# A change to a kernel

A Trainium2 kernel in raw Bass. Each change is traced through the code before it is run; then its result is given, and at the end why.

## The inputs

From the reference program:

~~~python
D_MODEL = 2048
BATCH = 1
SEQ = 256
DEPTH = 1
MEM_LEN = 256
EPS = 1e-6
POOL_WINDOWS = (2, 4, 8, 16)
POOL_GROUP_DIM = D_MODEL // 8
POOL_DIM = POOL_GROUP_DIM * len(POOL_WINDOWS)
HGRN_DK = 128
HGRN_DV = 128
HGRN_HEADS = D_MODEL // 256
HGRN_DIM = HGRN_HEADS * HGRN_DK
MIX_DIM = POOL_DIM + HGRN_DIM
IN_DIM = POOL_DIM + 4 * HGRN_DIM
CHUNK = 64
XATTN_HEADS = 4
XATTN_HEAD_DIM = D_MODEL // XATTN_HEADS
N_GROUPS = 4
EXPERTS_PER_GROUP = 4
N_EXPERTS = N_GROUPS * EXPERTS_PER_GROUP
TOP_K_INNER = 2
D_EXPERT = D_MODEL // 4
DEPTH_2 = 2
GRID_W = 64
D_MIX = D_MODEL
N_MIXERS = 4
D_GROUP = D_MIX // N_MIXERS
HEAD_DIM = 64
N_NA_HEADS = D_GROUP // HEAD_DIM
N_RET_HEADS = D_GROUP // HEAD_DIM
N_FFT_GROUPS = 4
FFT_GROUP_DIM = D_GROUP // N_FFT_GROUPS
NA_KH_MAX = 8
NA_KW = 16
RET_CHUNK = 128
CONV_WIDTH = 31
ROPE_BASE = 10000.0
N_IN_PIECES = 13
D_IN = N_IN_PIECES * D_GROUP
_drawn_inputs = setup_inputs
def setup_inputs(seed=0):
    out = dict(first_inputs(seed))
    for name, value in second_inputs(seed + 1).items():
        if name != "x":
            out[name + "_2"] = value
    return out
def setup_inputs(seed=0):
    import zlib
    import numpy as np
    out = dict(_drawn_inputs(seed))
    spreads = {}
    factors = {'norm_mix': 2.734,
     'pool_scale': 3.293,
     'hgrn_norm': 3.107,
     'norm_xattn': 4.638,
     'norm_mem': 8.0,
     'norm_ffn': 3.586,
     'norm_g_2': 8.0,
     'b_ada_2': 6.231,
     'na_rel_bias_2': 8.0,
     'conv_b_2': 8.0,
     'conv_ln_g_2': 8.0,
     'conv_ln_b_2': 8.0,
     'final_g_2': 5.522}
    for name, (base, spread) in spreads.items():
        noise = np.random.default_rng([zlib.crc32(name.encode()), seed]).standard_normal(out[name].shape)
        drawn = base * np.exp(spread * noise) if base else spread * noise
        out[name] = __import__('jax').numpy.asarray(drawn.astype(out[name].dtype))
    for name, factor in factors.items():
        out[name] = (out[name] * factor).astype(out[name].dtype)
    return out
~~~

## The kernel

This version passes the check below. Parts that the changes do not touch are left out, as marked.

~~~python
from contextlib import ExitStack
import numpy as np
import concourse.bass as bass
from concourse import mybir
F32 = mybir.dt.float32
F16 = mybir.dt.float16
I32 = mybir.dt.int32
ALU = mybir.AluOpType
ACT = mybir.ActivationFunctionType
AX = mybir.AxisListType
P = 128
T = 256
TT = T // P
D = 2048
KC = D // P
EPS = 1e-6
W_SCALE = 256.0
BLK = 2048
# ... lines 19 to 24 left out
SUB = 32
HALF = SUB // 2
NCH = T // SUB
X_HEADS = 4
X_DH = D // X_HEADS
GROUPS, PER_GROUP = 4, 4
N_EXP = GROUPS * PER_GROUP
D_EXP = 512
# ... lines 33 to 39 stand in the diff
PIECES = 13
Z_ORDER = [10, 11, 2, 3, 4, 6, 7, 8, 0, 5, 12, 1, 9]
FFT_AFTER, PW_AFTER = 45, 48
Z_UNITS = (7, 8, 10, 11)
# ... lines 44 to 49 left out
DH = 64
NEG = -1.0e30
def constants():
    p, t = np.arange(P), np.arange(T)
# ... lines 54 to 106 left out
    at, count = {}, [0]
# ... lines 108 to 139 left out
def build(nc, A, table, const_at, columns, router, out):
    ctx = ExitStack()
    with ctx:
        def sb(name, shape, dt=F32):
            return ctx.enter_context(nc.sbuf_tensor(name, shape, dt))
        sems = {}
        def S(name):
            if name not in sems:
                sems[name] = ctx.enter_context(nc.semaphore(name))
            return sems[name]
# ... lines 150 to 164 left out
        Z = sb("Z", [P, 52, T])
        Y = sb("Y", [P, KC, T])
        W = sb("W", [P, 4 * BLK])
        w0, w1, w2, w3 = (W[:, k * BLK:(k + 1) * BLK] for k in range(4))
        CT = sb("CT", [P, table.shape[1]])
        h_rows_hi = H[:, 0:BLK].bitcast(F16).rearrange("p (a d) -> p a d", a=TT)
        h_rows_lo = H[:, BLK:2 * BLK].bitcast(F16).rearrange("p (a d) -> p a d", a=TT)
        SM = sb("SM", [P, 64])
        Zf, Yf = Z[:, :, :].rearrange("p c t -> p (c t)"), Y[:, :, :].rearrange("p c t -> p (c t)")
        zh, zl = (Zf[:, k * 6144:k * 6144 + BLK].bitcast(F16).rearrange("p (c t) -> p c t", t=T) for k in range(2))
        qh, ql = (Zf[:, (32 + 8 * k) * T:(40 + 8 * k) * T].bitcast(F16).rearrange("p (c t) -> p c t", t=T) for k in range(2))
        yh, yl = (Yf[:, k * BLK:(k + 1) * BLK].bitcast(F16).rearrange("p (c t) -> p c t", t=T) for k in range(2))
        v_in = Zf[:, 40 * T:48 * T].rearrange("p (a n) -> p a n", a=TT)
        Vs = Zf[:, 16 * T:32 * T].rearrange("p (a d) -> p a d", a=TT)
        raw_rows = Zf[:, 32 * T:48 * T].rearrange("p (a d) -> p a d", a=TT)
        pair_sq = [Z[:, 48 + 2 * k:50 + 2 * k, :] for k in range(2)]
        pair_x = [Z[:, 2 * k:2 * k + 2, :] for k in range(2)]
        two_var, two_root, two_inv = SM[:, 48:52], SM[:, 52:56], SM[:, 56:60]
# ... lines 183 to 195 stand in the diff
        PC = sb("PC", [P, N_ROWS])
        ones = sb("ones", [P, P])
        eps = sb("eps", [P, 1])
        NS = sb("NS", [P, 3, T])
        ssum, nstd, rstd = NS[:, 0, :], NS[:, 1, :], NS[:, 2, :]
# ... lines 201 to 207 stand in the diff
        NAS = sb("NAS", [P, 32])
        CMB = sb("CMB", [P, TT * N_EXP])
        W2 = W[:, 0:BLK].bitcast(F16).rearrange("p (c t) -> p c t", t=T), W[:, BLK:2 * BLK].bitcast(F16).rearrange("p (c t) -> p c t", t=T)
        mh, ml = W2
        na_bias = W[:, 0:2 * BLK].rearrange("p (q h k) -> p q h k", q=TT, k=T)
        nv = w3[:, 1024:2048].rearrange("p (a n) -> p a n", a=TT)
        rv = Zf[:, 44 * T:48 * T].rearrange("p (a n) -> p a n", a=TT)
        CU = Y[:, :, :].rearrange("p c t -> p (c t)")[:, 0:4 * (T + TAPS - 1)].rearrange("p (c t) -> p c t", c=4)
        ca, csq = Y[:, 12:16, :], Y[:, 8:12, :]
        RO = Y[:, 5:7, :]
        GB = ctx.enter_context(nc.psum_tensor("GB", [P, 4, 512], F32))
        MB = ctx.enter_context(nc.psum_tensor("MB", [P, 4, 512], F32))
# ... lines 220 to 239 stand in the diff
        ident = const("ident")
        row_at, n = {}, 0
        for name, k in ROWS:
            row_at[name] = n
# ... lines 244 to 248 left out
        at = places()
        uses = bank_uses()
        Zn = Z[:, 32:48, :]
        ADA = w2.rearrange("p (a n) -> p a n", n=ADA_N)
        SUMS = w3.rearrange("p (a n) -> p a n", n=ADA_N)
        plan = ada_plan()
        INV = 1.0 / W_SCALE
# ... lines 256 to 383 left out
        def _(gp):
# ... lines 385 to 391 left out
            gp.memset(w3, 0.0).then_inc(S("bd_zeros"), 1)
# ... lines 393 to 403 left out
            def pooled(g):
# ... lines 405 to 410 left out
                gp.tensor_tensor(Y[:, 2 * g:2 * g + 2, :], tr, u[:, 2 * g:2 * g + 2, :], ALU.subtract).then_inc(S("pooled"), 1)
# ... lines 412 to 427 left out
            gp.dma_start(slot_index, A["slot_index"]).then_inc(S("index_in"), 16)
# ... lines 429 to 432 left out
        def _(act):
            def split(ph, j, i=0):
# ... lines 435 to 444 left out
                act.activation(w, raw[:, b % RAW, :], ACT.Copy, scale=W_SCALE).then_inc(hi_done, 1)
# ... lines 446 to 471 left out
            act.activation(SM[:, 24:40], col("c_2", 0, 16), ACT.Silu).then_inc(S("c_silu"), 1)
# ... lines 473 to 475 left out
            def evict_in(i, u):
                done(act, "w_in", 4 * i + 2 * u + 1)
                c = 4 * IN_ORDER[i] + 2 * u
                if c // 8 == 3:
                    act.activation(v_in[:, :, T * (c - 24) // 2:T * (c - 24) // 2 + T], GB[:, u, :].rearrange("p (a n) -> p a n", a=TT),
                                   ACT.Copy, scale=INV).then_inc(bank_free[u], 1)
                    return
                f = ACT.Sigmoid if c // 8 == 2 else ACT.Silu if c // 8 in (1, 4) else ACT.Copy
                act.activation(Z[:, c:c + 2, :], GB[:, u, :].rearrange("p (c t) -> p c t", t=T), f, scale=INV).then_inc(bank_free[u], 1)
            def bounds():
                act.wait_ge(S("lb_diff"), 1)
                act.activation(SM[:, 8:16], SM[:, 0:8], ACT.Sigmoid).then_inc(S("lb"), 1)
                act.activation(SM[:, 16:24], SM[:, 0:8], ACT.Sigmoid, scale=-1.0).then_inc(S("lb"), 1)
# ... lines 489 to 493 left out
            def logits_exp():
                act.wait_ge(S("lg_dve"), 1)
                act.activation(LG[:, 64:96], LG[:, 32:64], ACT.Exp, scale=-1.0).then_inc(S("lg_act"), 1)
            def exp_queries():
                act.wait_ge(S("exponents"), 1)
                act.wait_ge(ada_used[1], ADA_STEPS // 2)
                act.activation(w2, F, ACT.Exp).then_inc(S("exp_q"), 1)
            def exp_keys():
                act.wait_ge(S("exp_q"), 1)
                act.activation(F, F, ACT.Exp, scale=-1.0).then_inc(S("exp_k"), 1)
# ... lines 504 to 510 left out
            def key_rows(a):
                for g in (2 * a, 2 * a + 1):
                    act.wait_ge(S("rows_tr"), g + 1)
                    act.activation(w0[:, g * 512:g * 512 + 512], MB[:, 2 + g % 2, :], ACT.Copy).then_inc(S("rows_copied"), 1)
# ... lines 515 to 517 left out
            def out_rows(a):
                act.wait_ge(S("o_done"), a + 1)
                act.activation(O[:, a], MB[:, 0:2, :].rearrange("p b (h n) -> p (b h) n", n=P), ACT.Copy).then_inc(S("o_copied"), 1)
# ... lines 521 to 525 left out
            def out_root(a):
# ... lines 527 to 530 left out
                act.activation(R_O[a], ms.rearrange("p b n -> p (b n)"), ACT.Ln, bias=eps[:, :], scale=1.0 / P).then_inc(S("o_std"), 1)
                act.wait_ge(S("o_std"), 2 * a + 1)
                act.activation(R_O[a], R_O[a], ACT.Exp, scale=-0.5).then_inc(S("o_std"), 1)
# ... lines 534 to 538 left out
            def hgrn_hi(g):
                act.wait_ge(S("hgrn_y"), g - 1)
                act.activation(zh[:, 4 * g:4 * g + 4, :], Y[:, 4 * g:4 * g + 4, :], ACT.Copy).then_inc(S("mix_hi"), 1)
# ... lines 542 to 588 left out
            def parts(k, g, dst, src):
                act.wait_ge(S("norm_h"), 4 * k + g + 5)
                act.activation(dst[:, 4 * g:4 * g + 4, :], src[:, 4 * g:4 * g + 4, :], ACT.Copy).then_inc(S("norm_hi"), 1)
            def evict_to(ph, i, u):
                done(act, ph, 4 * i + 2 * u + 1)
                if ph == "wv":
                    n = T * (2 * i + u)
                    act.activation(Vs[:, :, n:n + T], GB[:, u, :].rearrange("p (a n) -> p a n", a=TT), ACT.Copy, scale=INV).then_inc(bank_free[u], 1)
                    return
                c = 4 * i + 2 * u + 16 * (ph == "wq")
                act.activation(Z[:, c:c + 2, :], GB[:, u, :].rearrange("p (c t) -> p c t", t=T), ACT.Copy, scale=INV).then_inc(bank_free[u], 1)
            def x_exps(h):
                act.wait_ge(S("x_max"), h + 1)
                for a in range(TT):
                    act.activation(x_p[:, h, a, :], MB[:, h % 2, a * T:a * T + T], ACT.Exp, bias=NAS[:, 4 * h + a:4 * h + a + 1],
                                   scale=X_DH ** -0.5, accum_out=NAS[:, 4 * h + 2 + a:4 * h + 3 + a]).then_inc(S("x_exp"), 1)
            def x_turned(h):
                act.wait_ge(S("x_ptr"), h + 1)
                act.activation(x_pt[:, h], MB[:, 2, :].rearrange("p (a k) -> p a k", k=T), ACT.Copy).then_inc(S("x_pt"), 1)
            def x_his(h, b):
                act.wait_ge(S("x_o"), 2 * h + b + 1)
                c = 4 * h + 2 * b
                act.activation(yh[:, c:c + 2, :], MB[:, b, :].rearrange("p (a k) -> p a k", k=T), ACT.Copy).then_inc(S("x_hi"), 1)
# ... lines 612 to 678 left out
            def pair_rows(p):
                act.wait_ge(S("p_tr"), p + 1)
                act.activation(raw_rows[:, :, T * p:T * p + T], MB[:, 2 + p % 2, :].rearrange("p (a n) -> p a n", a=TT), ACT.Copy).then_inc(S("p_rows"), 1)
            def rows_hi(q):
                act.wait_ge(S("p_rows"), 2 * q + 2)
                for a in range(TT):
                    act.activation(h_rows_hi[:, a, 512 * q:512 * q + 512], raw_rows[:, a, 512 * q:512 * q + 512], ACT.Copy,
                                   scale=r_inv[:, a:a + 1]).then_inc(S("rows_hi"), 1)
# ... lines 687 to 705 left out
                rows_hi(q)
            split("moe", 2)
            split("moe", 3)
            def gather_hi(c):
# ... lines 710 to 729 stand in the diff
            gather_hi(1)
            for n in range(MOE_STEPS):
                f, last = n // 8, n % 8 == 7
                for part in range(2):
# ... lines 734 to 740 left out
                    if n < GATE_UP:
                        if ending and f % 2 == 0:
                            for k in range(TILES):
# ... lines 744 to 777 left out
            for l in range(LAYERS):
                normed_hi(16 + 8 * l, Y, shift=lambda c: MOD[:, l, c:c + 1])
                ph = f"z{l}"
                def evict(i, u):
                    done(act, ph, 4 * i + 2 * u + 1)
                    n = Z_ORDER[i]
                    if n in (4, 8):
                        if l and n == 4 and u == 0:
                            act.wait_ge(ada_mm, 10)
                        act.activation((nv, rv)[n // 8][:, :, u * T:u * T + T], GB[:, u, :].rearrange("p (a n) -> p a n", a=TT),
                                       ACT.Copy, scale=INV).then_inc(bank_free[u], 1)
                        return
                    f = ACT.Sigmoid if n == 11 else ACT.Silu if n in (1, 5, 9, 12) else ACT.Copy
                    act.activation(Z[:, 4 * n + 2 * u:4 * n + 2 * u + 2, :], GB[:, u, :].rearrange("p (c t) -> p c t", t=T),
                                   f, scale=INV).then_inc(bank_free[u], 1)
# ... lines 793 to 798 left out
                def na_scale(c):
                    for h in (2 * c, 2 * c + 1):
                        act.wait_ge(S("na_p"), 8 * l + h + 1)
                        for a in range(TT):
                            act.activation(na_p(h)[:, a, :], na_p(h)[:, a, :], ACT.Copy,
                                           scale=NAS[:, 4 * (h % 4) + 2 + a:4 * (h % 4) + 3 + a]).then_inc(S("na_scaled"), 1)
                def na_turned(c):
                    for h in (2 * c, 2 * c + 1):
# ... lines 807 to 809 left out
                        act.activation(na_pt(h), MB[:, 2 + h % 2, :].rearrange("p (a k) -> p a k", k=T), ACT.Copy).then_inc(S("na_pt"), 1)
                def decay_back(c):
# ... lines 812 to 815 left out
                    for k in range(2):
                        h = 2 * c + k
                        act.activation(decays(c)[:, k, :], const("behind"), ACT.Copy, scale=LG[:, 16 + 8 * l + h:17 + 8 * l + h]).then_inc(S("decay_e"), 1)
# ... lines 819 to 821 left out
                def fft_channels(a):
                    fa = w2.rearrange("p (b n) -> p b n", n=512)
                    for b in range(2):
                        act.wait_ge(S("fft_mm"), 6 * l + 2 * a + b + 1)
                        act.activation(fa[:, 2 * a + b, :], MB[:, 2 + b, :], ACT.Copy).then_inc(S("fft_act"), 1)
                def fft_tokens():
                    fy = Z[:, 0:4, :]
                    for b in range(2):
                        act.wait_ge(S("fft_mm"), 6 * l + 4 + b + 1)
                        act.activation(fy[:, 2 * b:2 * b + 2, :], MB[:, 2 + b, :].rearrange("p (a k) -> p a k", k=T), ACT.Copy).then_inc(S("fft_act"), 1)
                def conv_mean():
                    act.wait_ge(S("conv_pe"), 2 * l + 1)
                    act.activation(ssum, GB[:, 2, 0:T], ACT.Copy, scale=1.0 / 512).then_inc(S("conv_act"), 1)
# ... lines 835 to 837 left out
                def conv_root():
                    act.wait_ge(S("conv_pe"), 2 * l + 2)
                    act.activation(nstd, GB[:, 2, T:2 * T], ACT.Sqrt, bias=eps[:, :], scale=1.0 / 512).then_inc(S("conv_act"), 1)
                def conv_silu():
                    act.wait_ge(S("conv_dve"), 5 * l + 5)
                    act.activation(ca, ca, ACT.Silu).then_inc(S("conv_s"), 1)
# ... lines 844 to 846 left out
                def ret_root():
                    act.wait_ge(S("ret_ms"), l + 1)
                    act.activation(Z[:, 24:28, :], MB[:, 0:2, :].rearrange("p b (a k) -> p (b a) k", k=T), ACT.Ln, bias=eps[:, :],
                                   scale=1.0 / DH).then_inc(S("ret_std"), 1)
                    act.wait_ge(S("ret_std"), 2 * l + 1)
                    act.activation(Z[:, 24:28, :], Z[:, 24:28, :], ACT.Exp, scale=-0.5).then_inc(S("ret_std"), 1)
                def mixed_hi(n, c, e):
                    act.wait_ge(S("mixed"), 5 * l + n)
                    act.activation(mh[:, c:e, :], Y[:, c:e, :], ACT.Copy).then_inc(S("mix_hi"), 1)
# ... lines 856 to 917 left out
        def _(dve):
# ... lines 919 to 937 left out
            def ada_add(u):
# ... lines 939 to 944 left out
                dve.tensor_scalar(mod, mod, INV, None, ALU.mult).then_inc(ada_mod, 1)
            adds = {("w_in", 22): 0, ("wk", 10): 1, ("wq", 9): 2, ("wv", 1): 3, ("wv", 11): 4, ("wo", 6): 5,
                    ("z0", 20): 7, ("z0", 33): 8, ("mix0", 14): 9, ("z1", 20): 10, ("z1", 33): 11}
            def split(ph, j, i=0):
# ... lines 949 to 953 left out
                dve.scalar_tensor_tensor(lo, raw[:, b % RAW, :], W_SCALE, hi, ALU.mult, ALU.subtract).then_inc(raw_taken[b % RAW], 1)
# ... lines 955 to 1030 left out
            dve.tensor_tensor(SM[:, 0:8], col("hgrn_lb_logits", 0, 8), col("hgrn_lb_logits", 8, 8), ALU.subtract).then_inc(S("lb_diff"), 1)
# ... lines 1032 to 1055 left out
            def exponents(k):
                if k == 0:
                    dve.tensor_tensor(F.rearrange("p (g s) -> p g s", s=HALF), ah, ah[:, :, HALF // 2 - 1:HALF // 2].broadcast_to([P, 2 * NG, HALF]),
                                      ALU.subtract).then_inc(S("exponents"), 1)
                elif k == 1:
                    dve.tensor_tensor(EO, a[:, :, HALF + HALF // 2 - 1:HALF + HALF // 2].broadcast_to([P, NG, HALF]), a[:, :, 0:HALF],
                                      ALU.subtract).then_inc(S("exponents"), 1)
                else:
                    dve.tensor_tensor(by_chunk(Y1), a[:, :, SUB - 1:SUB].broadcast_to([P, NG, SUB]), a, ALU.subtract).then_inc(S("exponents"), 1)
# ... lines 1065 to 1090 left out
            def queries_intra():
                dve.wait_ge(S("exp_q"), 1)
                pieces_in(dve, 4)
                dve.tensor_tensor(w2, w2, Q, ALU.mult).then_inc(S("q_intra"), 1)
# ... lines 1095 to 1109 left out
            def masked(t):
# ... lines 1111 to 1115 left out
                for c in range(4):
                    for half in range(2):
                        r = slice(SUB * c, SUB * c + HALF + half * HALF)
                        s = slice(half * HALF, half * HALF + HALF)
                        at_ = slice(SUB * c + half * HALF, SUB * c + half * HALF + HALF)
# ... lines 1121 to 1157 left out
            def hgrn_lo(g):
                dve.wait_ge(S("mix_hi"), g + 1)
                dve.tensor_tensor(zl[:, 4 * g:4 * g + 4, :], Y[:, 4 * g:4 * g + 4, :], zh[:, 4 * g:4 * g + 4, :], ALU.subtract).then_inc(S("mix_lo"), 1)
# ... lines 1161 to 1221 left out
            def evict_x(i, u, ph="w_out"):
                done(dve, ph, 4 * i + 2 * u + 1)
                x = XT[:, 4 * i + 2 * u:4 * i + 2 * u + 2, :]
                dve.scalar_tensor_tensor(x, GB[:, u, :].rearrange("p (c t) -> p c t", t=T), INV, x, ALU.mult, ALU.add).then_inc(bank_free[u], 1)
            def lows(k, g, dst, hi, src):
                dve.wait_ge(S("norm_hi"), 4 * k + g + 5)
                dve.tensor_tensor(dst[:, 4 * g:4 * g + 4, :], src[:, 4 * g:4 * g + 4, :], hi[:, 4 * g:4 * g + 4, :], ALU.subtract).then_inc(S("norm_lo"), 1)
# ... lines 1229 to 1239 left out
            def x_los(h, b):
                dve.wait_ge(S("x_hi"), 2 * h + b + 1)
                c = 4 * h + 2 * b
                dve.tensor_tensor(yl[:, c:c + 2, :], MB[:, b, :].rearrange("p (a k) -> p a k", k=T), yh[:, c:c + 2, :], ALU.subtract).then_inc(S("x_lo"), 1)
# ... lines 1244 to 1315 left out
            def rows_lo(q):
                dve.wait_ge(S("rows_hi"), 2 * q + 2)
                for a in range(TT):
                    dve.scalar_tensor_tensor(h_rows_lo[:, a, 512 * q:512 * q + 512], raw_rows[:, a, 512 * q:512 * q + 512], r_inv[:, a:a + 1],
                                             h_rows_hi[:, a, 512 * q:512 * q + 512], ALU.mult, ALU.subtract).then_inc(S("rows_lo"), 1)
# ... lines 1321 to 1329 left out
            gap, den, wa, wb, ce = v2(116, 1), v2(118, 1), v2(120, 1), v2(122, 1), v2(124, 4)
            count, before, past, over, dest = v2(136, 4), v2(144, 1), v2(146, 1), v2(148, 1), v2(150, 1)
            later, full, far = RT[:, 180:184], RT[:, 184:188], RT[:, 188:192]
            taken_by, owner, base = RT[:, 192:201], RT[:, 201:204], v2(204, 1)
            weight = RT[:, 160:176]
# ... lines 1335 to 1356 left out
            link(dve.tensor_scalar(full, counted, SLOT + 0.5, None, ALU.is_gt))
            for n in (2, 3):
                link(dve.scalar_tensor_tensor(full, counted, n * SLOT + 0.5, full, ALU.is_gt, ALU.add))
# ... lines 1360 to 1364 left out
            link(dve.scalar_tensor_tensor(far, later, float(SLOT), const("home"), ALU.mult, ALU.subtract))
            link(dve.scalar_tensor_tensor(count, far[:, None, :].broadcast_to([P, 2, 4]), 3.0 * SLOT, gsel, ALU.add, ALU.mult))
            link(dve.tensor_reduce(past, count, AX.X, ALU.add))
            link(dve.scalar_tensor_tensor(over, before, SLOT + 0.5, past, ALU.is_gt, ALU.mult))
            link(dve.scalar_tensor_tensor(dest, before, -1.0, base, ALU.add, ALU.add))
# ... lines 1370 to 1376 stand in the diff
            link(dve.tensor_reduce(owner, taken_by.rearrange("p (j g) -> p j g", j=SPARE), AX.X, ALU.add))
            dve.tensor_copy(OWNER[:, :], owner).then_inc(S("owner"), 1)
            def groups_left():
                dve.tensor_tensor(shift, lgg, spread(mx, 4), ALU.subtract).then_inc(S("r_exp_in"), 1)
                for g in range(GROUPS):
                    part = lg[:, :, GROUPS + 4 * g:GROUPS + 4 * g + 4]
                    link(dve.tensor_tensor(big[:, :, g, :], part, spread(gsel[:, :, g:g + 1], 4), ALU.mult))
                link(dve.tensor_reduce(sel, big.rearrange("p t g e -> p t e g"), AX.X, ALU.add))
            def best_two():
# ... lines 1386 to 1388 left out
                dve.tensor_tensor(gap, m2, m1, ALU.subtract).then_inc(S("r_exp_in"), 1)
            def combine():
# ... lines 1391 to 1400 left out
                dve.tensor_tensor(ce, oh1, oh2, ALU.add).then_inc(S("combine"), 1)
            def place_rows(t):
                dve.tensor_scalar(place[:, t, :], slot_index, dest[:, t, :], None, ALU.is_equal).then_inc(S("placed"), 1)
            def gather_lo(c):
# ... lines 1405 to 1426 stand in the diff
                dve.tensor_tensor(XT[:, c:c + 2, :], XT[:, c:c + 2, :], unsorted_bank(q, b).rearrange("p (c t) -> p c t", t=T), ALU.add).then_inc(S("un_add"), 1)
            gather_lo(0)
            gather_lo(1)
            rows_lo(1)
# ... lines 1431 to 1503 left out
            for l in range(LAYERS):
# ... lines 1505 to 1566 left out
                def conv_centre():
                    dve.wait_ge(S("conv_act"), 2 * l + 1)
                    dve.tensor_tensor(ca, ca, ssum[:, None, :].broadcast_to([P, 4, T]), ALU.subtract).then_inc(S("conv_dve"), 1)
# ... lines 1570 to 1600 left out
                def mixed_lo(n, c, e):
                    dve.wait_ge(S("mix_hi"), 4 + 5 * l + n)
                    dve.tensor_tensor(ml[:, c:e, :], Y[:, c:e, :], mh[:, c:e, :], ALU.subtract).then_inc(S("mix_lo"), 1)
# ... lines 1604 to 1686 left out
        def _(pe):
# ... lines 1688 to 1708 left out
            def block(ph, m, x=(xh, xl), ready=None, rows=False, between=None, late=(0, 1, 2, 3)):
# ... lines 1710 to 1718 left out
                product(ph, m, m % 4 // 2, m % 2 * 8, m % 2 == 0, m % 2 == 1, groups, x, rows, between).then_inc(block_done[s % SPL], 1)
# ... lines 1720 to 1759 left out
            def scores(t):
# ... lines 1761 to 1763 left out
                for c in range(4):
                    for h in range(HEADS):
                        at_ = h * T + t * P + c * SUB
# ... lines 1767 to 1957 left out
            pe.matmul(counted[:, 0:4], const("upper"), gsel[:, 0:4], start=True, stop=True, skip_group_check=True)
            pe.matmul(counted[:, 4:8], const("upper"), gsel[:, 4:8], start=False, stop=False, skip_group_check=True)
            pe.matmul(counted[:, 4:8], ones[:, :], gsel[:, 0:4], start=False, stop=True, skip_group_check=True)
            pe.matmul(counted[:, 8:12], ones[:, :], gsel[:, 0:4], start=False, stop=False, skip_group_check=True)
            pe.matmul(counted[:, 8:12], ones[:, :], gsel[:, 4:8], start=False, stop=True, skip_group_check=True).then_inc(S("r_pe"), 1)
            def gather(c):
                if c == 1:
                    pe.wait_ge(S("owner"), 1)
                if c >= 2:
                    pe.wait_ge(S("ga_hi"), c - 1)
                    pe.wait_ge(S("ga_lo"), c - 1)
                if c % 4 == 0:
                    pe.wait_ge(S("rows_lo"), c // 2 + 2)
                for low, rows in enumerate((h_rows_hi, h_rows_lo)):
                    for a in range(TT):
                        ins = pe.matmul(gather_bank(c, low), rows[:, a, c * P:c * P + P], place_h[:, a, :], start=a == 0, stop=a == 1)
                ins.then_inc(S("ga_mm"), 1)
            def turn_places():
                pe.wait_ge(S("ga_hi"), KC)
# ... lines 1977 to 2005 stand in the diff
                if c0 == 0:
                    pe.wait_ge(S("y_lo_ev"), 12)
                else:
                    pe.wait_ge(S("sq"), SQ_AT["two"] + n + 2)
                pe.wait_ge(S("sq_add"), ADD_AT["two"] + n)
                for c in range(c0, c1):
                    token_sum(GB[:, 0, 0:2], SQ[:, c, :], c == 0, c == KC - 1)
                    ins = token_sum(GB[:, 0, 2:4], SQG[:, c, :], False, c == KC - 1)
                if c1 == KC:
                    ins.then_inc(S("norm_ms"), 1)
            def bank_ready(n, k):
                f = n // 8
                if n < GATE_UP:
                    j = f // 2
                    if f % 2 == 0:
                        if j:
# ... lines 2022 to 2032 stand in the diff
                q = f - 8
                if q == 0:
                    pe.wait_ge(S("g_ev"), 12 + k + 1)
                elif q == 1:
                    pe.wait_ge(S("t_lo"), 12 + k + 1)
                elif k < 2:
                    pe.wait_ge(S("y_lo_ev"), 4 * (q - 2) + k + 1)
                else:
                    pe.wait_ge(S("un_add"), 2 * (q - 2) + k - 1)
            pe.wait_ge(S("placed"), 2)
            pe.wait_ge(S("p_rows"), 8)
            pe.wait_ge(ada_mod, 7)
# ... lines 2045 to 2051 stand in the diff
                if n < GATE_UP:
                    o_bank, j = (up_bank if f % 2 else gate_bank), f // 2
                    x_hi, x_lo, c0 = xs_hi, xs_lo, 2 * kh
                else:
                    o_bank, j, e = out_bank, f - 8, kh // 2
                    x_hi, x_lo, c0 = hid_t[2 * e], hid_t[2 * e + 1], kh % 2 * 2
                for c in range(2):
                    taken(pe, "moe", 2 * n + c)
                    if f == 0:
                        pe.wait_ge(S("ga_hi"), 2 * n + c + 1)
                        pe.wait_ge(S("ga_lo"), 2 * n + c + 1)
                    if f == 8 and kh % 2 == 0 and c == 0:
                        pe.wait_ge(S("t_lo"), 4 * e + 4)
                    for k in range(TILES):
# ... lines 2066 to 2074 stand in the diff
                            ins.then_inc(block_done[s % SPL], 1)
                        if n < 7 and k == 0:
                            gather(2 * n + 2 + c)
                        if n == 7 and c == 0 and k == 0:
# ... lines 2079 to 2089 left out
            for l in range(LAYERS):
# ... lines 2091 to 2111 left out
                def na_out(c):
# ... lines 2113 to 2117 left out
                    for k in range(TT):
                        for h in (2 * c, 2 * c + 1):
                            ins = pe.matmul(GB[rows_of_head(h), 3, 0:T], nv[:, k, h * DH:h * DH + DH], na_pt(h)[:, k, :], start=k == 0, stop=k == 1,
                                            skip_group_check=True)
# ... lines 2122 to 2142 left out
                def ret_out(c):
# ... lines 2144 to 2149 left out
                    for k in range(TT):
                        for h in (2 * c, 2 * c + 1):
                            ins = pe.matmul(GB[rows_of_head(h), 3, 0:T], rv[:, k, h * DH:h * DH + DH], decays(c)[:, h % 2, k * T:k * T + T], start=k == 0, stop=k == 1,
                                            skip_group_check=True)
# ... lines 2154 to 2260 left out
    row, column = t // GRID_W, t % GRID_W
# ... lines 2262 to 2267 left out
def laid_out(name, w):
# ... lines 2269 to 2288 left out
    if name == "w_ada_2":
        return w.reshape(LAYERS, KC, P, 6, ADA_N).transpose(0, 3, 1, 2, 4).reshape(LAYERS * 6, KC, P, ADA_N)
    return w
def lay_out(inputs, nc):
    tables = constants()
    arrays, A, const_at, at = {}, {}, {}, 0
    given = dict(zip(INPUTS, (np.asarray(inputs[n]) for n in INPUTS)))
    arrays["columns"] = np.ascontiguousarray(np.concatenate([given.pop(n).reshape(-1, P).T for n, _ in ROWS], 1))
    arrays["router"] = rows_of(np.concatenate([given.pop("router_group")[0], given.pop("router_expert")[0]], 1))
    for name in given:
        arrays[name] = np.ascontiguousarray(laid_out(name, given[name]))
        A[name] = nc.dram_tensor(name, arrays[name].shape, F32, kind="ExternalInput").ap()
    for name, v in tables.items():
# ... lines 2302 to 2308 stand in the diff
    columns = nc.dram_tensor("columns", arrays["columns"].shape, F32, kind="ExternalInput").ap()
    router = nc.dram_tensor("router", arrays["router"].shape, F32, kind="ExternalInput").ap()
    out = nc.dram_tensor("out", (4, P, 4 * T), F32, kind="ExternalOutput").ap()
    build(nc, A, table, const_at, columns, router, out)
    return arrays
def kernel(**inputs):
# ... lines 2315 to 2319 left out
    y = np.asarray(r.results[0]["out"]).reshape(4, P, 4, T).swapaxes(1, 2).reshape(D, T)
    return np.ascontiguousarray(y.T).reshape(1, T, D)
~~~

## The check

Each version is built for the chip and then run in the instruction-level simulator with its race detector on. The run must end, and the outputs must be finite and agree with the reference within bounds. A version can fail by a data race, a semaphore race, a deadlock, NaN or inf, wrong values, a read of memory that it has not written, or a refusal by the build. The simulator fills memory that was never written with NaN and refuses most reads of bytes that still belong to an earlier tile.

## Change 1, to the kernel above

~~~diff
--- before.py
+++ after.py
@@ -33,7 +33,9 @@
 TILES = 4
 SLOT = P // 2
 SPARE = 3
-ROWS_SORTED = TILES * P
+PLACES = (TILES + 1) * P
+ROWS_SORTED = (GROUPS + SPARE) * SLOT
+HALF_EXP = D_EXP // 2
 GATE_UP = 2 * PER_GROUP * 8
 MOE_STEPS = GATE_UP + 4 * PER_GROUP * 2
 LAYERS = 2
@@ -183,13 +185,13 @@
         r_var, r_root, r_inv = SM[:, 42:44], SM[:, 44:46], SM[:, 46:48]
         x_p = w0.rearrange("p (b a k) -> p b a k", b=X_HEADS, k=T)
         x_pt = w1.rearrange("p (b a k) -> p b a k", b=X_HEADS, k=T)
-        xs_hi, xs_lo = (Zf[:, k * 4096:(k + 1) * 4096].bitcast(F16).rearrange("p (c n) -> p c n", n=ROWS_SORTED) for k in range(2))
+        xs_hi, xs_lo = (Zf[:, k * 4096:k * 4096 + KC * ROWS_SORTED // 2].bitcast(F16).rearrange("p (c n) -> p c n", n=ROWS_SORTED) for k in range(2))
         HID = Zf[:, 8192:8192 + TILES * D_EXP].rearrange("p (k n) -> p k n", n=D_EXP)
         y_hi, y_lo = (Zf[:, k * 1024:(k + 1) * 1024].bitcast(F16).rearrange("p (k n) -> p k n", n=512) for k in range(2))
         hid_at = [Yf[:, k * 1024:(k + 1) * 1024] for k in range(4)] + [H[:, k * 1024:(k + 1) * 1024] for k in range(4)]
-        hid_t = [a.bitcast(F16).rearrange("p (c n) -> p c n", n=ROWS_SORTED) for a in hid_at]
-        slot_index = w2[:, 0:ROWS_SORTED]
-        place = w2[:, ROWS_SORTED:3 * ROWS_SORTED].rearrange("p (a n) -> p a n", a=TT)
+        hid_t = [a[:, 0:2 * ROWS_SORTED].bitcast(F16).rearrange("p (c n) -> p c n", n=ROWS_SORTED) for a in hid_at]
+        slot_index = w2[:, 0:PLACES]
+        place = w2[:, PLACES:3 * PLACES].rearrange("p (a n) -> p a n", a=TT)
         place_h = w3[:, 0:ROWS_SORTED].bitcast(F16).rearrange("p (a n) -> p a n", a=TT)
         ring_hi = [w0.bitcast(F16), w_hi[:, :, :].rearrange("p a n -> p (a n)")]
         ring_lo = [w1.bitcast(F16), w_lo[:, :, :].rearrange("p a n -> p (a n)")]
@@ -201,7 +203,7 @@
         RW = sb("RW", [P, KC, GROUPS + N_EXP])
         RT = sb("RT", [P, 224])
         OWNER = sb("OWNER", [P, SPARE], I32)
-        PT = sb("PT", [P, TILES, T], F16)
+        PT = sb("PT", [P, TILES + 1, T], F16)
         MOD = sb("MOD", [P, LAYERS, 3 * KC])
         GAIN = sb("GAIN", [P, KC])
         LG = sb("LG", [P, 96])
@@ -220,20 +222,24 @@
         SQ_AT = {"x": 0, "wo": 4, "two": 12, "mix0": 18, "mix1": 26}
         ADD_AT = {"x": 0, "wo": 2, "two": 8, "mix0": 12, "mix1": 18}
         r_all, r_first, r_diag = MB[:, 1, 0:T], MB[:, 2, 0:T], NS[:, 0, :]
+        def width(k):
+            return D_EXP if k < 3 else HALF_EXP
+        def turned_at(k):
+            return slice(k * P, min(k * P + P, ROWS_SORTED))
         def bank(b):
             return GB[:, b % 8, :] if b % 8 < 4 else MB[:, b % 8 - 4, :]
         def gate_bank(j, k):
-            return bank(k)
+            return bank(k)[:, 0:width(k)]
         def up_bank(j, k):
-            return bank(4 + k)
+            return bank(4 + k)[:, 0:width(k)]
         def turned_bank(j, k):
-            return bank(4 + k)
+            return bank(4 + k)[:, 0:width(k)]
         def out_bank(q, k):
-            return bank(4 * (q % 2) + k)
+            return bank(4 * (q % 2) + k)[:, 0:width(k)]
         def unsorted_bank(q, b):
-            return out_bank(q, 2 + b)
+            return bank(4 * (q % 2) + 2 + b)
         def gather_bank(c, low):
-            return bank((5, 6, 7, 4)[2 * (c % 2) + low])
+            return bank((5, 6, 7, 4)[2 * (c % 2) + low])[:, 0:ROWS_SORTED]
         def const(name, rows=P):
             at, n = const_at[name]
             return CT[0:rows, at:at + n]
@@ -710,20 +716,21 @@
                 act.wait_ge(S("ga_mm"), c + 1)
                 act.activation(xs_hi[:, c, :], gather_bank(c, 0), ACT.Copy).then_inc(S("ga_hi"), 1)
             def place_turned():
-                for b in range(2):
+                for b in range(3):
                     act.wait_ge(S("pt_mm"), b + 1)
-                    act.activation(PT[:, 2 * b:2 * b + 2, :], MB[:, 1 + b, :].rearrange("p (k t) -> p k t", t=T), ACT.Copy).then_inc(S("pt"), 1)
+                    n = min(2, TILES + 1 - 2 * b)
+                    act.activation(PT[:, 2 * b:2 * b + n, :], MB[:, 1 + b, 0:n * T].rearrange("p (k t) -> p k t", t=T), ACT.Copy).then_inc(S("pt"), 1)
             def silu(j, k):
                 if j:
                     act.wait_ge(S("tr_mm"), 4 * (j - 1) + k + 1)
-                act.activation(HID[:, k, :], gate_bank(j, k), ACT.Silu, scale=INV).then_inc(S("g_ev"), 1)
+                act.activation(HID[:, k, 0:width(k)], gate_bank(j, k), ACT.Silu, scale=INV).then_inc(S("g_ev"), 1)
             def turned_hi(j, k):
                 act.wait_ge(S("tr_mm"), 4 * j + k + 1)
-                act.activation(hid_t[2 * j][:, :, k * P:k * P + P], turned_bank(j, k).rearrange("p (c n) -> p c n", n=P), ACT.Copy).then_inc(S("t_hi"), 1)
+                act.activation(hid_t[2 * j][:, :, turned_at(k)], turned_bank(j, k).rearrange("p (c n) -> p c n", c=4), ACT.Copy).then_inc(S("t_hi"), 1)
             def out_hi(q, k):
                 if q:
                     act.wait_ge(S("un_mm"), 2 * q)
-                act.activation(y_hi[:, k, :], out_bank(q, k), ACT.Copy, scale=INV).then_inc(S("y_hi_ev"), 1)
+                act.activation(y_hi[:, k, 0:width(k)], out_bank(q, k), ACT.Copy, scale=INV).then_inc(S("y_hi_ev"), 1)
             def gained_square(c):
                 return act.activation(SQG[:, c, :], XT[:, c, :], ACT.Square, scale=col("norm_final", c))
             gather_hi(0)
@@ -1370,7 +1377,7 @@
             link(dve.tensor_tensor(dest, dest, over, ALU.add))
             dve.wait_ge(S("index_in"), 16)
             for t in range(TT):
-                dve.tensor_scalar(place_h[:, t, :], slot_index, dest[:, t, :], None, ALU.is_equal).then_inc(S("placed"), 1)
+                dve.tensor_scalar(place_h[:, t, :], slot_index[:, 0:ROWS_SORTED], dest[:, t, :], None, ALU.is_equal).then_inc(S("placed"), 1)
             rows_lo(0)
             spare = const("spare").rearrange("p (j g) -> p j g", j=SPARE)
             link(dve.tensor_tensor(taken_by.rearrange("p (j g) -> p j g", j=SPARE), later[:, None, 1:4].broadcast_to([P, SPARE, GROUPS - 1]), spare, ALU.is_le))
@@ -1405,22 +1412,22 @@
                 dve.wait_ge(S("ga_mm"), c + 1)
                 dve.tensor_copy(xs_lo[:, c, :], gather_bank(c, 1)).then_inc(S("ga_lo"), 1)
             def weigh():
-                dve.wait_ge(S("pt_mm"), 3)
-                dve.tensor_scalar(weight, MB[:, 3, 256:272], INV, None, ALU.mult).then_inc(S("weight"), 1)
+                dve.wait_ge(S("pt_mm"), 4)
+                dve.tensor_scalar(weight, MB[:, 0, 0:4 * TILES], INV, None, ALU.mult).then_inc(S("weight"), 1)
             def make_hid(j, k):
                 dve.wait_ge(S("g_ev"), 4 * j + k + 1)
                 if j == 0 and k == 0:
                     dve.wait_ge(S("weight"), 1)
-                dve.scalar_tensor_tensor(HID[:, k, :], up_bank(j, k), weight[:, 4 * k + j:4 * k + j + 1], HID[:, k, :],
+                dve.scalar_tensor_tensor(HID[:, k, 0:width(k)], up_bank(j, k), weight[:, 4 * k + j:4 * k + j + 1], HID[:, k, 0:width(k)],
                                          ALU.mult, ALU.mult).then_inc(S("u_ev"), 1)
             def turned_lo(j, k):
                 dve.wait_ge(S("t_hi"), 4 * j + k + 1)
-                at_ = slice(k * P, k * P + P)
-                dve.tensor_tensor(hid_t[2 * j + 1][:, :, at_], turned_bank(j, k).rearrange("p (c n) -> p c n", n=P), hid_t[2 * j][:, :, at_],
+                at_ = turned_at(k)
+                dve.tensor_tensor(hid_t[2 * j + 1][:, :, at_], turned_bank(j, k).rearrange("p (c n) -> p c n", c=4), hid_t[2 * j][:, :, at_],
                                   ALU.subtract).then_inc(S("t_lo"), 1)
             def out_lo(q, k):
                 dve.wait_ge(S("y_hi_ev"), 4 * q + k + 1)
-                dve.scalar_tensor_tensor(y_lo[:, k, :], out_bank(q, k), INV, y_hi[:, k, :], ALU.mult, ALU.subtract).then_inc(S("y_lo_ev"), 1)
+                dve.scalar_tensor_tensor(y_lo[:, k, 0:width(k)], out_bank(q, k), INV, y_hi[:, k, 0:width(k)], ALU.mult, ALU.subtract).then_inc(S("y_lo_ev"), 1)
             def unsort_add(q, b):
                 dve.wait_ge(S("un_mm"), 2 * q + b + 1)
                 c = 4 * q + 2 * b
@@ -1977,29 +1984,29 @@
                 pe.wait_ge(S("ga_lo"), KC)
                 pe.wait_ge(S("placed"), 4)
                 pe.wait_ge(S("combine"), 1)
-                for k in range(TILES):
+                for k in range(TILES + 1):
                     for a in range(TT):
                         ins = pe.transpose(MB[:, 1 + k // 2, k % 2 * T + a * P:k % 2 * T + a * P + P], place[:, a, k * P:k * P + P], ident)
-                    if k in (1, 3):
+                    if k in (1, 3, 4):
                         ins.then_inc(S("pt_mm"), 1)
                 ce = RT[:, 124:132]
-                for k in range(TILES):
+                for k in range(TILES + 1):
+                    o = MB[:, 0, 4 * min(k, 3):4 * min(k, 3) + 4]
                     for a in range(TT):
-                        ins = pe.matmul(MB[:, 3, 256 + 4 * k:260 + 4 * k], place[:, a, k * P:k * P + P], ce[:, 4 * a:4 * a + 4],
-                                        start=k == 0 and a == 0, stop=a == 1, skip_group_check=True)
+                        ins = pe.matmul(o, place[:, a, k * P:k * P + P], ce[:, 4 * a:4 * a + 4], start=k == 0 and a == 0, stop=a == 1, skip_group_check=True)
                 ins.then_inc(S("pt_mm"), 1)
             def turn_hid(j, k):
                 pe.wait_ge(S("u_ev"), 4 * j + k + 1)
-                for c in range(4):
+                for c in range(width(k) // P):
                     ins = pe.transpose(turned_bank(j, k)[:, c * P:c * P + P], HID[:, k, c * P:c * P + P], ident)
                 ins.then_inc(S("tr_mm"), 1)
             def unsort(q, b):
                 pe.wait_ge(S("y_lo_ev"), 4 * q + 4)
                 for n in range(2):
-                    d = (2 * b + n) * P
                     for k in range(TILES):
+                        d, turned = ((2 * b + n) * P, k) if k < 3 else (b * P, 3 + n)
                         for y in (y_hi, y_lo):
-                            ins = pe.matmul(unsorted_bank(q, b)[:, n * T:n * T + T], y[:, k, d:d + P], PT[:, k, :],
+                            ins = pe.matmul(unsorted_bank(q, b)[:, n * T:n * T + T], y[:, k, d:d + P], PT[:, turned, :],
                                             start=n == 0 and k == 0 and y is y_hi, stop=k == TILES - 1 and y is y_lo, skip_group_check=True)
                 ins.then_inc(S("un_mm"), 1)
             def two_sums(c0, c1, n):
@@ -2022,11 +2029,9 @@
                             pe.wait_ge(S("g_ev"), 4 * (j - 1) + k + 1)
                     elif j == 0:
                         if k == 0:
-                            pe.wait_ge(S("ga_lo"), KC)
-                        elif k < 3:
+                            pe.wait_ge(S("weight"), 1)
+                        else:
                             pe.wait_ge(S("pt"), k)
-                        else:
-                            pe.wait_ge(S("weight"), 1)
                     else:
                         pe.wait_ge(S("t_lo"), 4 * (j - 1) + k + 1)
                     return
@@ -2045,7 +2050,7 @@
             gather(0)
             gather(1)
             owners = [pe.value_load(OWNER[0:1, k:k + 1], min_val=0, max_val=GROUPS - 1) for k in range(SPARE)]
-            groups_of = [(owners[0], 0), (owners[1], 1), (owners[2], 2), (3, 3)]
+            groups_of = [(owners[0], 0), (owners[1], 1), (owners[2], 2)]
             for n in range(MOE_STEPS):
                 f, kh = n // 8, n % 8
                 hi, lo = (r[n % 2].rearrange("p (c g n) -> p c g n", g=GROUPS, c=2) for r in (ring_hi, ring_lo))
@@ -2066,9 +2071,14 @@
                         if kh == 0 and c == 0:
                             bank_ready(n, k)
                         for x, w, part in ((x_hi, hi, 0), (x_hi, lo, 1), (x_lo, hi, 2)):
-                            for r, g in zip((0, SLOT), groups_of[k]):
-                                v = w[:, c, g, :] if isinstance(g, int) else w[:, c, bass.ds(g, 1), :]
-                                ins = pe.matmul(o_bank(j, k)[r:r + SLOT], x[:, c0 + c, k * P + r:k * P + r + SLOT], v,
+                            for h in range(2):
+                                r, at_ = h * SLOT, min(k * P + h * SLOT, ROWS_SORTED - SLOT)
+                                if k == 3:
+                                    v = w[:, c, 3, :].rearrange("p (m h n) -> p m h n", h=2, n=P)[:, :, h, :]
+                                else:
+                                    g = groups_of[k][h]
+                                    v = w[:, c, g, :] if isinstance(g, int) else w[:, c, bass.ds(g, 1), :]
+                                ins = pe.matmul(o_bank(j, k)[r:r + SLOT], x[:, c0 + c, at_:at_ + SLOT], v,
                                                 start=kh == 0 and c == 0 and part == 0, stop=kh == 7 and c == 1 and part == 2, skip_group_check=True)
                         if k == TILES - 1:
                             s = at["moe"][1] + 2 * n + c
@@ -2302,7 +2312,7 @@
         const_at[name] = (at, v.shape[1])
         at += v.shape[1]
     arrays["table"] = np.concatenate(list(tables.values()), 1)
-    slots = np.array([4, 0, 5, 1, 6, 2, 3, 7])
+    slots = np.array([4, 0, 5, 1, 6, 2, 3, 7, 7, 3])
     arrays["slot_index"] = np.tile((slots[:, None] * SLOT + np.arange(SLOT)).reshape(-1).astype(np.float32), (P, 1))
     A["slot_index"] = nc.dram_tensor("slot_index", arrays["slot_index"].shape, F32, kind="ExternalInput").ap()
     table = nc.dram_tensor("table", arrays["table"].shape, F32, kind="ExternalInput").ap()
~~~

### Trace

1. Hunks in order.
 - Constants: PLACES=(4+1)*128=640, ROWS_SORTED=(4+3)*64=448 (was 512), HALF_EXP=256.
 - Views: `xs_hi/xs_lo` and `hid_t` narrow to 448 columns; `slot_index` and `place` widen to 640; `place_h` narrows.
 - `PT` gains a fifth tile.
 - Bank helpers get `width(k)` (512, or 256 for k=3) and `turned_at(k)`; `unsorted_bank` becomes a whole bank; `gather_bank` becomes 448 wide.
 - ACT: `place_turned` runs three trips; `silu`, `turned_hi` and `out_hi` use the widths.
 - DVE: `place_h` compares 448 columns; `weigh` waits for pt_mm 4 and reads MB bank 0; `make_hid`, `turned_lo` and `out_lo` use the widths.
 - PE: five place tiles are turned, the weight product moves to MB bank 0, `turn_hid` and `unsort` treat k=3 specially, `bank_ready` waits change, and `groups_of` loses its fourth entry.
 - PE expert matmul: tile 3 splits columns over two row halves.
 - Host: `slots` gets ten entries.

2. View sizes. `xs_hi` takes KC*448/2 = 3584 words, which is 7168 F16 = 16*448; the second starts at word 4096, and HID stays at 8192. `hid_t` takes 896 words = 1792 F16 = 4*448. `place_h` takes 448 words = 896 F16 = 2*448. `place` is `w2[:, 640:1920]`, two rows of 640, inside BLK=2048. PT grows by 256*2 = 512 bytes per partition; the whole sum cannot be formed because other allocations are left out.

3. Does the wider `place` touch new bytes of w2 whose owner is still live? The old span was 0..1536, the new one 0..1920. `ADA` splits w2 in rows of ADA_N; `w_ada_2` reshaped to six pieces of a 3*D output (MOD holds 3*KC columns of 128) gives ADA_N=1024, so the old span already entered both rows, 0..1023 and 1024..2047. The waits before the slot_index load are in left-out lines. No printed line shows a user confined to 1536..1920 in this phase.

4. Slot contents. Position blocks of 64 hold slots 4,0,5,1,6,2,3,7,7,3, so 640 values match PLACES. The gather keeps positions 0..447, which drops slot 7. Can slot 7 hold a token? `full` counts thresholds 64, 128 and 192, and 256 tokens give at most three overflows in all (256 in one group gives 3; 65+65+65+61 gives 3). An overflow's `past` is 3*SLOT plus `later`*SLOT minus home, so the first spare is slot 4 and the third is slot 6. Slot 7 stays empty, and its one-hot columns are zero.

5. Expert matmul, k=3. `at_ = min(384 + 64h, 384)` is 384 for both h, so both halves take slot 3's rows as stationary data. `v` is `w[:, c, 3, :]` as (m=2, h=2, n=128) with h fixed: h=0 takes column chunks 0 and 2, h=1 takes 1 and 3. The output is `o_bank(j, k)[r:r + SLOT]` with 256 columns: 2*128 elements on each side. The moving operand has two free dimensions and the output one. The ds(g,1) operand already gives a three-dimensional view against a two-dimensional output, though with a size-1 dimension only; the hardware pattern takes several steps. Start at (kh 0, c 0, part 0) clears bits in the quadrants written, 0–63 for h=0 and 64–127 for h=1, so neither half clears the other. That follows the bank-by-quadrant zero region in the Trainium skill's PSUM page.

6. Turning HID, k=3. `turn_hid` makes two 128-column transposes. Each transposed block m has columns 0..63 from h=0 and 64..127 from h=1, so bank columns in 64s run chunk 0,1,2,3. `rearrange("p (c n) -> p c n", c=4)` gives n=64, and `turned_at(3)` is 384..448. Both sides are [128,4,64]. For k=0 the shapes are [128,4,128] and 0..128. The order agrees with the down projection's c0+c.

7. Unsort. In output step q, `y[:, 3, 0:256]` has rows 0–63 holding chunks 0,2 and rows 64–127 chunks 1,3. Output chunk 2b+n needs m=b, h=n: `d = b*P`, and `turned = 3+n`. PT[3] comes from positions 384..511 (slots 3,7): only rows 0–63 are nonzero. PT[4] comes from 512..639 (slots 7,3): only rows 64–127. The selection is right for b=0,n=0; b=0,n=1; and b=1,n=1. Unselected rows are finite and multiplied by zero.

8. Is anything read in the unwritten half of a narrowed bank or tile? `silu`, `make_hid`, `out_hi` and `out_lo` all cut at width(k), and unsort reads only to b*128+128 = 256 in y tile 3. `unsorted_bank` is full width, and its start at n=0,k=0 clears the bank while n=1 overwrites clear bits. Closed.

9. Weights. `o` is columns 0,4,8,12 and again 12 for k=4. Only k=0,a=0 starts; k=1 finds clear bits; k=4 adds to k=3. Rows 0–63 receive slot 3 from k=3 and zero (slot 7) from k=4, rows 64–127 the reverse, so both halves of HID tile 3 get slot 3's weight in `weight[:, 12+j]`. All 16 columns read by `weigh` are written.

10. Bank 0 of MB: it is `gather_bank(odd, 1)`. `turn_places` first waits ga_hi and ga_lo for KC=16, so copies out of banks 4–7 are complete. Transposes then fill MB1 (k=0,1), MB2 (2,3) and MB3 columns 0..255 (4); pt_mm goes 1,2,3, then 4 after the weights. ACT waits 1,2,3 and reads n=2,2,1 tiles; DVE waits 4 and reads MB0. No two engines share a bank.

11. `bank_ready` at f=1, j=0: bank 4 waits weight 1, banks 5,6,7 wait pt 1,2,3. Each wait matches the reader of that bank. The removed ga_lo wait is implied by the one in `turn_places`, earlier on the PE queue. PT[4] is ready for unsort because PE passed pt 3.

12. Could waiting for weight at k=0 rather than k=3 close a cycle? Between k=0 and k=3 of n=8, c=0, PE increments nothing: `block_done` is raised at k=3, and the gathers stop at n=6. Whatever DVE does before `weigh` therefore cannot depend on the delayed work any more than it did. ACT's third PT copy follows the second within `place_turned`, with pt_mm 3 already sent by PE. No deadlock.

13. Reuse in the out phase: q=0 waits on g_ev, q=1 on t_lo, q≥2 on y_lo_ev for k<2 and un_add for k=2,3, which are the banks 2+b of that set. `unsorted_bank` keeps the same bank numbers. PE's `groups_of[k]` is indexed only in the branch k≠3, so three entries suffice.

14. Weighing. Layout, counts and banks agree from gather to unsort. The riskiest new access is the two-dimensional moving view with a flat 256-column output; its 2*128 count matches `o_bank(j, k)` cut by `width(k)`. The weight read in MB0 is closed by `dve.wait_ge(S("pt_mm"), 4)` and PE's wait on weight. A pass is expected, with small doubt left for builder shape checks and hidden w2 users.

Verdict before the run: it passes the check (chance of passing: 88 in 100).

### Result

The version passed the check. It also gave the right result on a Trainium2 chip.

## Why change 1 passed

A near version failed with a data race:

~~~text
PsumBankConflict: PSUM bank conflict (core 0): PE WRITE(GB) and the earlier PE WRITE(GB) both use PSUM bank 2, partitions 0-31, and nothing orders them: the earlier instruction is PE instruction #9941 and engine PE is only synchronized with PE instructions through #9867. PSUM collision: two Tensor Engine matmuls from different row tiles (stationary operands at SBUF partitions 0 and 64, tiling mode 64x128) write the same PSUM bank quadrant (partitions 0-127 and 0-127) without ordering. The PE array runs different row tiles of one tiling mode concurrently; on trn2 this is NRT error 1004 (PSUM_COLLISION) at 4 or more fp32 columns per matmul and silently wrong sums at 1-2 columns.
[cut]
~~~

From that version to this one (the hunks that bear on the fault; 5 others are left out):

~~~diff
--- before.py
+++ after.py
@@ -34,5 +34,5 @@
 SLOT = P // 2
 SPARE = 3
-PLACES = TILES * P
+PLACES = (TILES + 1) * P
 ROWS_SORTED = (GROUPS + SPARE) * SLOT
 HALF_EXP = D_EXP // 2
@@ -204,5 +204,5 @@
         RT = sb("RT", [P, 224])
         OWNER = sb("OWNER", [P, SPARE], I32)
-        PT = sb("PT", [P, TILES, T], F16)
+        PT = sb("PT", [P, TILES + 1, T], F16)
         MOD = sb("MOD", [P, LAYERS, 3 * KC])
         GAIN = sb("GAIN", [P, KC])
@@ -717,7 +717,8 @@
                 act.activation(xs_hi[:, c, :], gather_bank(c, 0), ACT.Copy).then_inc(S("ga_hi"), 1)
             def place_turned():
-                for b in range(2):
+                for b in range(3):
                     act.wait_ge(S("pt_mm"), b + 1)
-                    act.activation(PT[:, 2 * b:2 * b + 2, :], MB[:, 1 + b, :].rearrange("p (k t) -> p k t", t=T), ACT.Copy).then_inc(S("pt"), 1)
+                    n = min(2, TILES + 1 - 2 * b)
+                    act.activation(PT[:, 2 * b:2 * b + n, :], MB[:, 1 + b, 0:n * T].rearrange("p (k t) -> p k t", t=T), ACT.Copy).then_inc(S("pt"), 1)
             def silu(j, k):
                 if j:
@@ -1984,14 +1985,14 @@
                 pe.wait_ge(S("placed"), 4)
                 pe.wait_ge(S("combine"), 1)
-                for k in range(TILES):
+                for k in range(TILES + 1):
                     for a in range(TT):
                         ins = pe.transpose(MB[:, 1 + k // 2, k % 2 * T + a * P:k % 2 * T + a * P + P], place[:, a, k * P:k * P + P], ident)
-                    if k in (1, 3):
+                    if k in (1, 3, 4):
                         ins.then_inc(S("pt_mm"), 1)
                 ce = RT[:, 124:132]
-                for k in range(TILES):
+                for k in range(TILES + 1):
+                    o = MB[:, 0, 4 * min(k, 3):4 * min(k, 3) + 4]
                     for a in range(TT):
-                        ins = pe.matmul(MB[:, 3, 256 + 4 * k:260 + 4 * k], place[:, a, k * P:k * P + P], ce[:, 4 * a:4 * a + 4],
-                                        start=k == 0 and a == 0, stop=a == 1, skip_group_check=True)
+                        ins = pe.matmul(o, place[:, a, k * P:k * P + P], ce[:, 4 * a:4 * a + 4], start=k == 0 and a == 0, stop=a == 1, skip_group_check=True)
                 ins.then_inc(S("pt_mm"), 1)
             def turn_hid(j, k):
@@ -2004,7 +2005,7 @@
                 for n in range(2):
                     for k in range(TILES):
-                        rows, d = (slice(0, P), (2 * b + n) * P) if k < 3 else (slice(n * SLOT, n * SLOT + SLOT), b * P)
+                        d, turned = ((2 * b + n) * P, k) if k < 3 else (b * P, 3 + n)
                         for y in (y_hi, y_lo):
-                            ins = pe.matmul(unsorted_bank(q, b)[:, n * T:n * T + T], y[rows, k, d:d + P], PT[rows, k, :],
+                            ins = pe.matmul(unsorted_bank(q, b)[:, n * T:n * T + T], y[:, k, d:d + P], PT[:, turned, :],
                                             start=n == 0 and k == 0 and y is y_hi, stop=k == TILES - 1 and y is y_lo, skip_group_check=True)
                 ins.then_inc(S("un_mm"), 1)
@@ -2314,5 +2313,5 @@
         at += v.shape[1]
     arrays["table"] = np.concatenate(list(tables.values()), 1)
-    slots = np.array([4, 0, 5, 1, 6, 2, 3, 3])
+    slots = np.array([4, 0, 5, 1, 6, 2, 3, 7, 7, 3])
     arrays["slot_index"] = np.tile((slots[:, None] * SLOT + np.arange(SLOT)).reshape(-1).astype(np.float32), (P, 1))
     A["slot_index"] = nc.dram_tensor("slot_index", arrays["slot_index"].shape, F32, kind="ExternalInput").ap()
~~~

The place most easily broken is `unsort` for tile 3. There rows 0–63 of `y` hold chunks 0 and 2 and rows 64–127 hold chunks 1 and 3, so each output chunk needs only half the rows.

The near version took that half by slicing the contraction: `slice(n * SLOT, n * SLOT + SLOT)` on both operands. Stationary operands then started at SBUF partitions 0 (n=0) and 64 (n=1), and both wrote one `unsorted_bank(q, b)`. The message names exactly this: row tiles at 0 and 64, mode 64x128, GB bank 2, which is `bank(2)`, the result of `unsorted_bank(0, 0)` or `unsorted_bank(2, 0)`. The two instructions are not named by source line; n=0 and n=1 at k=3 are the likely pair.

The rule is in the message and in the Trainium skill's PSUM page: two row tiles of one tiling mode may not write one bank and quadrant unordered, and PE issue order does not prevent it.

This version keeps all 128 rows: `y[:, k, d:d + P], PT[:, turned, :]`. The fifth place tile and slots `3, 7, 7, 3` put zeros in the unwanted half, because slot 7 stays empty. Every product is then full height. The expert matmuls also split by 64, but on output partitions (column tiles), with `x[:, ...]` full height, which that page allows. The near version on a chip: not run.

The trace in hindsight. Step 7 decided the values: `turned = 3+n` selects the wanted half, with zeros in the other rows. It treated this as a question of correct selection only. Neither it nor step 5, which covered zero regions, asked whether two row tiles meet in one bank, the hazard the full-height contraction avoids. Step 14 instead named the 2*128 moving view as riskiest. The result settles that view and the hidden-w2-user doubt of steps 3 and 14 for this run. Steps 3 and 4 rested partly on left-out lines: the waits before the slot_index load, and the computation of `later`, `base` and `home`.

To carry over. When a change makes some matmuls contract over only half the partitions, check whether operands starting at SBUF partitions 0 and 64 write the same PSUM bank and quadrant; contracting over all rows with zeros in the unwanted half avoids row tiles.
